# A change to a kernel

A Trainium2 kernel in Tile. Each change is traced through the code before it is run; then its result is given, and at the end why.

## The inputs

From the reference program:

~~~python
D_MODEL = 1024
BATCH = 1
SEQ = 512
DEPTH = 2
PLE_DIM = 256
HEAD_DIM = 128
MIX_WIDTH = D_MODEL
N_HEADS_A = MIX_WIDTH // (2 * HEAD_DIM)
A_QK_DIM = HEAD_DIM // 2
A_V_DIM = HEAD_DIM
N_HEADS_B = MIX_WIDTH // (2 * HEAD_DIM)
N_HEADS_C = MIX_WIDTH // HEAD_DIM
ROPE_THETA = 500000.0
ROPE_FRACTION = 4
QBLK = 128
DILATED_PATTERNS = ((128, 1), (512, 4), (2048, 16))
FORGET_BIAS_INIT = 2.0
RMS_EPS = 1e-6
N_EVEN = (DEPTH + 1) // 2
N_ODD = DEPTH // 2
A_QK_WIDTH = N_HEADS_A * 2 * A_QK_DIM
A_V_WIDTH = N_HEADS_A * A_V_DIM
B_WIDTH = N_HEADS_B * HEAD_DIM
EVEN_IN = 2 * A_QK_WIDTH + A_V_WIDTH + 3 * B_WIDTH + N_HEADS_B + MIX_WIDTH
ODD_IN = 4 * MIX_WIDTH
kernel_name = 'hybrid_diff_fox_dilated_block'
_drawn_inputs = setup_inputs
def setup_inputs(seed: int = 0) -> dict:
    key = jax.random.key(seed)
    ks = jax.random.split(key, 24)
    def nrm(k, shape, scale):
        return scale * jax.random.normal(k, shape, jnp.float32)
    def gain(k, shape):
        return 1.0 + 0.02 * jax.random.normal(k, shape, jnp.float32)
    positions = (jnp.arange(SEQ, dtype=jnp.int32)[None, :]
                 + jax.random.randint(ks[2], (BATCH, 1), 0, 1024, dtype=jnp.int32))
    return {
        'x': nrm(ks[0], (BATCH, SEQ, D_MODEL), 1.0),
        'p': nrm(ks[1], (DEPTH, BATCH, SEQ, PLE_DIM), 1.0),
        'positions': positions,
        'norm_g': gain(ks[3], (DEPTH, D_MODEL)),
        'w_in_even': nrm(ks[4], (N_EVEN, D_MODEL, EVEN_IN), D_MODEL ** -0.5),
        'b_forget': FORGET_BIAS_INIT + 0.1 * jax.random.normal(ks[5], (N_EVEN, N_HEADS_B), jnp.float32),
        'qn_a': gain(ks[6], (N_EVEN, A_QK_DIM)),
        'kn_a': gain(ks[7], (N_EVEN, A_QK_DIM)),
        'qn_b': gain(ks[8], (N_EVEN, HEAD_DIM)),
        'kn_b': gain(ks[9], (N_EVEN, HEAD_DIM)),
        'lam_q1': nrm(ks[10], (N_EVEN, A_QK_DIM), 0.1),
        'lam_k1': nrm(ks[11], (N_EVEN, A_QK_DIM), 0.1),
        'lam_q2': nrm(ks[12], (N_EVEN, A_QK_DIM), 0.1),
        'lam_k2': nrm(ks[13], (N_EVEN, A_QK_DIM), 0.1),
        'subln_g': gain(ks[14], (N_EVEN, A_V_DIM)),
        'w_out_even': nrm(ks[15], (N_EVEN, MIX_WIDTH, D_MODEL), MIX_WIDTH ** -0.5),
        'w_in_odd': nrm(ks[16], (N_ODD, D_MODEL, ODD_IN), D_MODEL ** -0.5),
        'qn_c': gain(ks[17], (N_ODD, HEAD_DIM)),
        'kn_c': gain(ks[18], (N_ODD, HEAD_DIM)),
        'w_out_odd': nrm(ks[19], (N_ODD, MIX_WIDTH, D_MODEL), MIX_WIDTH ** -0.5),
        'w_ple': nrm(ks[20], (DEPTH, PLE_DIM, D_MODEL), PLE_DIM ** -0.5),
        'w_ple_gate': nrm(ks[21], (DEPTH, D_MODEL, D_MODEL), D_MODEL ** -0.5),
    }
def setup_inputs(seed=0):
    import zlib
    import numpy as np
    out = dict(_drawn_inputs(seed))
    spreads = {}
    factors = {'norm_g': 4.44,
     'b_forget': 40.124,
     'qn_a': 8.0,
     'kn_a': 8.0,
     'qn_b': 8.0,
     'kn_b': 8.0,
     'lam_q1': 8.0,
     'lam_q2': 2.864,
     'subln_g': 8.0,
     'qn_c': 8.0,
     'kn_c': 8.0}
    for name, (base, spread) in spreads.items():
        noise = np.random.default_rng([zlib.crc32(name.encode()), seed]).standard_normal(out[name].shape)
        drawn = base * np.exp(spread * noise) if base else spread * noise
        out[name] = __import__('jax').numpy.asarray(drawn.astype(out[name].dtype))
    for name, factor in factors.items():
        out[name] = (out[name] * factor).astype(out[name].dtype)
    return out
~~~

## The kernel

This version passes the check below.

~~~python
import math
from collections import deque
from contextlib import ExitStack
import numpy as np
import concourse.bass as bass
import concourse.tile as tile
from concourse import mybir
from concourse.masks import make_identity
from concourse._compat import with_exitstack
F32 = mybir.dt.float32
F32R = mybir.dt.float32r
I32 = mybir.dt.int32
AF = mybir.ActivationFunctionType
OP = mybir.AluOpType
AX = mybir.AxisListType
P = 128
S = 512
D = 1024
NT = S // P
KS = D // P
EPS = 1e-6
BIG = 1e30
LAM_INIT = 0.2
PLE = 256
THETA = 500000.0
WBUFS = 6
RAWBUFS = 3
ARENA = 13
T2BUFS = 8
PBUFS = 4
PTBUFS = 3
@with_exitstack
def trunk_kernel(
    ctx: ExitStack,
    tc: tile.TileContext,
    x, p, positions, norm_g, w_in_even, b_forget, qn_a, kn_a, qn_b, kn_b,
    lam_q1, lam_k1, lam_q2, lam_k2, subln_g, w_out_even, w_in_odd, qn_c, kn_c,
    w_out_odd, w_ple, w_ple_gate, out,
):
    nc = tc.nc
    V, A, G, T = nc.vector, nc.scalar, nc.gpsimd, nc.tensor
    cpool = ctx.enter_context(tc.tile_pool(name="cpool", bufs=1))
    sb = ctx.enter_context(tc.tile_pool(name="sb", bufs=1))
    psum = ctx.enter_context(tc.tile_pool(name="psum", bufs=1, space=bass.MemoryType.PSUM))
    cnt = [0]
    def nm(s):
        cnt[0] += 1
        return f"{s}{cnt[0]}"
    def t2(shape=(P, 512), dt=F32):
        return sb.tile(list(shape), dt, tag="t2", bufs=T2BUFS, name=nm("t2_"))
    def sm(n=8):
        return sb.tile([P, 8], F32, tag="sm", bufs=24, name=nm("sm_"))[:, :n]
    def arena(shape, dt=F32):
        return sb.tile(list(shape), dt, tag="arena", bufs=ARENA, name=nm("ar_"))
    def psU(lab=""):
        return psum.tile([P, 512], F32, tag="U", bufs=3, name=nm("pu_" + lab))
    def psS():
        return psum.tile([P, 512], F32, tag="S", bufs=2, name=nm("ps_"))
    def psX():
        return psum.tile([P, 4, P], F32, tag="X", bufs=2, name=nm("px_"))
    def psO():
        return psum.tile([P, 512], F32, tag="O", bufs=1, name=nm("po_"))
    def const(shape, name, dt=F32):
        return cpool.tile(list(shape), dt, tag=name, name=name)
    A.preload_act_table_set("natural_log_exp_and_others")
    x2 = x[0]
    out2 = out[0]
    wie, wio = w_in_even[0], w_in_odd[0]
    consts = {}
    def bcast_row(row, n, tl):
        nc.sync.dma_start(out=tl, in_=row.rearrange("(o n) -> o n", o=1).broadcast_to((P, n)))
        return tl
    def column(row, name, reps=1):
        n = row.shape[0]
        tl = const([P, 1], name)
        for r in range(reps):
            nc.sync.dma_start(out=tl[r * n:(r + 1) * n, :], in_=row.rearrange("(n o) -> n o", o=1))
        return tl
    ident = const([P, P], "ident")
    make_identity(nc, ident)
    rcol = const([P, NT], "rcol")
    rcol2 = const([P, NT], "rcol2")
    rrow = const([P, 512], "rrow")
    onesd = const([P, P], "onesd")
    G.memset(onesd, 1.0 / P)
    gcols = const([P, 2, KS], "gcols")
    A.dma_start(out=gcols, in_=norm_g.rearrange("l (k q) -> q l k", q=P))
    def newton(y, ms, tmp):
        V.tensor_tensor(tmp, y, y, op=OP.mult)
        V.tensor_tensor(tmp, tmp, ms, op=OP.mult)
        V.tensor_scalar(tmp, tmp, -0.5, 1.5, op0=OP.mult, op1=OP.add)
        V.tensor_tensor(y, y, tmp, op=OP.mult)
    def rstd_small(ss, scale, w, y=None):
        ms = sm(w)
        V.tensor_scalar(ms, ss, scale, EPS, op0=OP.mult, op1=OP.add)
        y = sm(w) if y is None else y
        A.activation(y, ms, AF.Ln)
        A.activation(y, y, AF.Exp, scale=-0.5)
        tmp = sm(w)
        newton(y, ms, tmp)
        return y
    def split(hi, lo, src, gain=None):
        if gain is not None:
            A.activation(hi, src, AF.Copy, scale=gain)
            V.scalar_tensor_tensor(lo, src, gain, hi.bitcast(F32), op0=OP.mult, op1=OP.subtract)
            return
        A.activation(hi, src, AF.Copy)
        V.tensor_tensor(lo, src, hi.bitcast(F32), op=OP.subtract)
    def prep_slices(wap, ranges, nk, layer=None):
        tiles = [None] * (nk // 2)
        def mk(s):
            raw = sb.tile([P, 2, 512], F32, tag="raw", bufs=RAWBUFS, name=nm("raw"))
            o = 0
            for (c0, n) in ranges:
                nc.sync.dma_start(out=raw[:, :, o:o + n],
                                  in_=wap[s * 256:(s + 1) * 256, c0:c0 + n].rearrange("(k q) n -> q k n", q=P))
                o += n
            hi = sb.tile([P, 2, 512], F32R, tag="wh", bufs=WBUFS, name=nm("wh"))
            lo = sb.tile([P, 2, 512], F32R, tag="wl", bufs=WBUFS, name=nm("wl"))
            if layer is None:
                split(hi, lo, raw)
            else:
                for k in range(2):
                    split(hi[:, k, :], lo[:, k, :], raw[:, k, :], gcols[:, layer, 2 * s + k:2 * s + k + 1])
            tiles[s] = (hi, lo)
        return tiles, [lambda s=s: mk(s) for s in range(nk // 2)]
    def act_pair(n):
        return [[arena([P, 4, 512], F32R) for _ in range(2)] for _ in range(n)]
    def mm3(ps, lh, ll, rh, rl, first, last):
        T.matmul(ps, lh, rh, start=first, stop=False)
        T.matmul(ps, lh, rl, start=False, stop=False)
        T.matmul(ps, ll, rh, start=False, stop=last)
    def proj(ps, act, w, t, a=0, b=512):
        for k in range(KS):
            hi, lo = act[k // 4]
            wh, wl = w[k // 2]
            sl = slice(t * P, (t + 1) * P)
            mm3(ps, hi[:, k % 4, sl], lo[:, k % 4, sl], wh[:, k % 2, a:b], wl[:, k % 2, a:b],
                k == 0, k == KS - 1)
    def projT(ps, act, w, col, tok=slice(0, 512)):
        for k in range(KS):
            hi, lo = act[k // 4]
            wh, wl = w[k // 2]
            sl = slice(col, col + P)
            mm3(ps, wh[:, k % 2, sl], wl[:, k % 2, sl], hi[:, k % 4, tok], lo[:, k % 4, tok],
                k == 0, k == KS - 1)
    clock = [0]
    later = {}
    def defer(n, f):
        later.setdefault(clock[0] + n, []).append(f)
    def run_deferred():
        for f in later.pop(clock[0], []):
            f()
    def to_act(src, act, t):
        for a in range(2):
            px = psX()
            for b in range(4):
                T.transpose(px[:, b, :], src[:, (4 * a + b) * P:(4 * a + b + 1) * P], ident)
            hi, lo = act[a]
            split(hi[:, :, t * P:(t + 1) * P], lo[:, :, t * P:(t + 1) * P], px)
    def row_scale(t0, t1):
        px = psX()
        for t in range(t0, t1):
            diag = t2((P, P))
            V.tensor_single_scalar(diag, ident, rcol[:, t:t + 1], op=OP.mult)
            T.matmul(px[:, t, :], onesd, diag, start=True, stop=True)
        A.activation(rrow[:, t0 * P:t1 * P].rearrange("p (t n) -> p t n", n=P), px[:, t0:t1, :], AF.Copy,
                     scale=float(P))
    def setup_a():
        pos_i = const([P, NT], "pos_i", I32)
        nc.sync.dma_start(out=pos_i, in_=positions[0].rearrange("(t p) -> p t", p=P))
        gt, lmt = t2(), t2()
        ga_q = bcast_row(qn_a[0], 64, gt[:, 0:64])
        ga_k = bcast_row(kn_a[0], 64, gt[:, 64:128])
        gc_q = bcast_row(qn_c[0], 128, gt[:, 128:256])
        gc_k = bcast_row(kn_c[0], 128, gt[:, 256:384])
        lams = [bcast_row(v_[0], 64, lmt[:, 64 * i:64 * i + 64])
                for i, v_ in enumerate((lam_q1, lam_k1, lam_q2, lam_k2))]
        sc = {
            "aq": column(qn_a[0], "sc_aq", 2), "ak": column(kn_a[0], "sc_ak", 2),
            "bq": column(qn_b[0], "sc_bq"), "bk": column(kn_b[0], "sc_bk"),
            "cq": column(qn_c[0], "sc_cq"), "ck": column(kn_c[0], "sc_ck"),
        }
        subg = column(subln_g[0], "subg")
        bfc = const([P, 1], "bfc")
        G.memset(bfc, 0.0)
        for h in range(4):
            nc.sync.dma_start(out=bfc[32 * h:32 * h + 1, :], in_=b_forget[0:1, h:h + 1])
        causal = const([P, 512], "causal")
        G.memset(causal, 0.0)
        G.affine_select(out=causal, in_=causal, pattern=[[-1, 512]], compare_op=OP.is_ge,
                        fill=BIG, base=384, channel_multiplier=1)
        inv = np.exp((np.float32(-math.log(THETA)) * np.arange(16, dtype=np.float32)
                      / np.float32(16)).astype(np.float32)).astype(np.float32)
        posf = const([P, NT], "posf")
        G.tensor_copy(posf, pos_i)
        def axpb(o, a, m, b):
            G.tensor_scalar(o, a, float(m), float(b), op0=OP.mult, op1=OP.add)
        def gmul(o, a, b):
            G.tensor_tensor(o, a, b, op=OP.mult)
        def gadd(o, a, b):
            G.tensor_tensor(o, a, b, op=OP.add)
        ang, nn, hsq = t2((P, NT, 16)), t2((P, NT, 16)), t2((P, NT, 16))
        for j in range(16):
            axpb(ang[:, :, j], posf, inv[j], 0.0)
        TWO_PI = 2 * math.pi
        c1 = 6.28125
        c2 = float(np.float32(np.round((TWO_PI - c1) * 2**21) / 2**21))
        c3 = float(np.float32(TWO_PI - c1 - c2))
        MAGIC = 12582912.0
        axpb(nn, ang, 1.0 / TWO_PI, MAGIC)
        axpb(nn, nn, 1.0, -MAGIC)
        for c in (c1, c2, c3):
            axpb(hsq, nn, -c, 0.0)
            gadd(ang, ang, hsq)
        axpb(ang, ang, 0.5, 0.0)
        gmul(hsq, ang, ang)
        def series(first, last):
            acc = t2((P, NT, 16))
            axpb(acc, hsq, (-1.0) ** (last // 2) / math.factorial(last), 0.0)
            for n in range(last - 2, first, -2):
                axpb(acc, acc, 1.0, (-1.0) ** (n // 2) / math.factorial(n))
                gmul(acc, acc, hsq)
            axpb(acc, acc, 1.0, 1.0)
            return acc
        sh = series(1, 15)
        gmul(sh, sh, ang)
        ch = series(0, 16)
        sint, cost = const([P, NT, 16], "sint"), const([P, NT, 16], "cost")
        gmul(sint, sh, ch)
        axpb(sint, sint, 2.0, 0.0)
        gmul(cost, sh, sh)
        axpb(cost, cost, -2.0, 1.0)
        def rope_tables(half, gq, gk, name):
            rot = 2 * half
            cs, sn = (cost, sint) if half == 16 else (cost[:, :, 0:16:2], sint[:, :, 0:16:2])
            cg = const([P, NT, 2, rot], name + "c")
            sg = const([P, NT, 2, rot], name + "s")
            for i, g in enumerate((gq, gk)):
                g1 = g[:, None, 0:half].to_broadcast([P, NT, half])
                g2 = g[:, None, half:rot].to_broadcast([P, NT, half])
                gmul(cg[:, :, i, 0:half], cs, g1)
                gmul(cg[:, :, i, half:rot], cs, g2)
                gmul(sg[:, :, i, half:rot], sn, g1)
                gmul(sg[:, :, i, 0:half], sn, g2)
                axpb(sg[:, :, i, 0:half], sg[:, :, i, 0:half], -1.0, 0.0)
            return cg, sg
        tabA = rope_tables(8, ga_q, ga_k, "tabA")
        tabC = rope_tables(16, gc_q, gc_k, "tabC")
        for key, f, rot, reps in (("aq", -(64 ** -0.5), 16, 2), ("ak", 1.0, 16, 2),
                                  ("bq", -(128 ** -0.5), 0, 1), ("bk", 1.0, 0, 1),
                                  ("cq", -(128 ** -0.5), 32, 1), ("ck", 1.0, 32, 1)):
            if f != 1.0:
                axpb(sc[key], sc[key], f, 0.0)
            if rot:
                for r in range(reps):
                    G.memset(sc[key][64 * r:64 * r + rot, :], f)
        axpb(subg, subg, 1.0 - LAM_INIT, 0.0)
        lam = const([P, 1], "lam")
        lt = sm(4)
        for i in range(2):
            jk = t2((P, 64))
            V.tensor_tensor_reduce(out=jk, in0=lams[2 * i], in1=lams[2 * i + 1], scale=1.0, scalar=0.0,
                                   op0=OP.mult, op1=OP.add, accum_out=lt[:, i:i + 1])
            A.activation(lt[:, 2 + i:3 + i], lt[:, i:i + 1], AF.Exp)
        V.tensor_tensor(lam, lt[:, 2:3], lt[:, 3:4], op=OP.subtract)
        V.tensor_single_scalar(lam, lam, LAM_INIT, op=OP.add)
        consts.update(sc=sc, subg=subg, bfc=bfc, causal=causal, tabA=tabA, tabC=tabC, lam=lam)
    def setup_c():
        causal = consts["causal"]
        biasc = sb.tile([P, 512], F32, tag="ckb", bufs=1, name="biasc")
        di = t2((P, 512), I32)
        G.iota(di, pattern=[[-1, 512]], base=384 + 512, channel_multiplier=1)
        mult = t2()
        tmi = t2((P, 512), I32)
        tmf = t2()
        V.tensor_single_scalar(tmi, di, 3, op=OP.bitwise_and)
        V.tensor_copy(tmf, tmi)
        V.tensor_single_scalar(mult, tmf, 0.0, op=OP.is_equal)
        tmi = t2((P, 512), I32)
        V.tensor_single_scalar(tmi, di, 15, op=OP.bitwise_and)
        tmf = t2()
        V.tensor_copy(tmf, tmi)
        V.scalar_tensor_tensor(mult, tmf, 0.0, mult, op0=OP.is_equal, op1=OP.add)
        tmf = t2()
        V.tensor_copy(tmf, di)
        V.scalar_tensor_tensor(mult, tmf, float(512 + 128), mult, op0=OP.is_le, op1=OP.add)
        V.tensor_single_scalar(biasc, mult, 2.0, op=OP.is_equal)
        V.tensor_single_scalar(biasc, biasc, -math.log(2.0), op=OP.mult)
        V.tensor_single_scalar(tmf, mult, 3.0, op=OP.is_equal)
        V.scalar_tensor_tensor(biasc, tmf, -math.log(3.0), biasc, op0=OP.mult, op1=OP.add)
        V.tensor_single_scalar(tmf, mult, 0.0, op=OP.is_equal)
        V.scalar_tensor_tensor(biasc, tmf, BIG, biasc, op0=OP.mult, op1=OP.add)
        V.tensor_tensor(biasc, biasc, causal, op=OP.add)
        consts["biasc"] = biasc
    def qk_post(ps, qk, t, kind):
        ng = 8 if kind == "a" else 4
        w = 512 // ng
        raw = t2()
        A.activation(raw, ps, AF.Copy)
        sq = t2()
        A.activation(sq, ps, AF.Square)
        ss = sm(ng)
        V.tensor_reduce(ss, sq.rearrange("p (g w) -> p g w", w=w), axis=AX.X, op=OP.add)
        if kind != "b":
            cg, sg = consts["tabA"] if kind == "a" else consts["tabC"]
            rot = cg.shape[-1]
            half = rot // 2
            hg = ng // 2
            v4 = raw.rearrange("p (i g w) -> p i g w", i=2, w=w)
            tt = t2((P, 2, 2, hg, rot))
            for i in range(2):
                x12 = v4[:, i, :, 0:rot]
                def tb(tab, a, b):
                    return tab[:, t, i, None, a:b].to_broadcast([P, hg, b - a])
                G.tensor_tensor(tt[:, 1, i, :, 0:half], v4[:, i, :, half:rot], tb(sg, 0, half), op=OP.mult)
                G.tensor_tensor(tt[:, 1, i, :, half:rot], v4[:, i, :, 0:half], tb(sg, half, rot), op=OP.mult)
                G.tensor_tensor(tt[:, 0, i, :, :], x12, tb(cg, 0, rot), op=OP.mult)
                G.tensor_tensor(x12, tt[:, 0, i, :, :], tt[:, 1, i, :, :], op=OP.add)
        V.tensor_single_scalar(ss, ss, rcol2[:, t:t + 1], op=OP.mult)
        y = rstd_small(ss, 1.0 / w, ng)
        V.tensor_single_scalar(y, y, rcol[:, t:t + 1], op=OP.mult)
        rg = raw.rearrange("p (g w) -> p g w", w=w)
        V.tensor_tensor(rg, rg, y[:, :, None].to_broadcast([P, ng, w]), op=OP.mult)
        def finish():
            px = psX()
            for b in range(4):
                T.transpose(px[:, b, :], raw[:, b * P:(b + 1) * P], ident)
            for i, s_ in enumerate((consts["sc"][kind + "q"], consts["sc"][kind + "k"])):
                hi, lo = (q_[:, i, :, t * P:(t + 1) * P] for q_ in qk)
                split(hi, lo, px[:, 2 * i:2 * i + 2, :], s_)
        defer(2, finish)
    queue = deque()
    credit = [0.0]
    def attend(rate):
        credit[0] = min(credit[0] + rate, 2.0 * rate)
        ends = []
        while queue and credit[0] > 0 and queue[0][0] <= clock[0]:
            _, cost, stage = queue.popleft()
            credit[0] -= cost
            ends.append(stage())
        return ends
    def scores(qk, hh, p0, pn, i, bias, pt):
        n = P * (i + 1)
        ps = psS()
        (qh, kh), (ql, kl) = ((q_[p0:p0 + pn, 0, hh, i * P:(i + 1) * P], q_[p0:p0 + pn, 1, hh, 0:n]) for q_ in qk)
        mm3(ps[:, :n], qh, ql, kh, kl, True, True)
        st_ = sm(3)
        V.tensor_tensor_reduce(out=pt, in0=ps[:, :n], in1=bias, scale=1.0, scalar=BIG,
                               op0=OP.add, op1=OP.min, accum_out=st_[:, 0:1])
        A.activation(pt, pt, AF.Exp, bias=st_[:, 0:1], scale=-1.0, accum_out=st_[:, 1:2])
        return st_
    def head_steps(kind, hh, qk, v, vcol, fin, first, extra=None):
        box = {}
        def ptile():
            return sb.tile([P, 512], F32, tag="P", bufs=PBUFS, name=nm("P"))
        def step(i):
            n = P * (i + 1)
            off = 384 - P * i
            if kind == "b":
                ck, cq, h = extra
                if i == 0:
                    box["ck"] = t2()
                    G.partition_broadcast(box["ck"], ck[32 * h:32 * h + 1, :])
                bt = t2()
                V.scalar_tensor_tensor(bt[:, :n], box["ck"][:, :n], cq[:, i, h:h + 1],
                                       consts["causal"][:, off:512], op0=OP.subtract, op1=OP.add)
                bias = bt[:, :n]
            else:
                bias = consts["causal" if kind == "a" else "biasc"][:, off:512]
            p1 = ptile()[:, :n]
            if kind == "a":
                p2 = ptile()[:, :n]
                s1 = scores(qk, hh, 0, 64, i, bias, p1)
                s2 = scores(qk, hh, 64, 64, i, bias, p2)
            else:
                s1 = scores(qk, hh, 0, P, i, bias, p1)
            def end():
                V.reciprocal(s1[:, 2:3], s1[:, 1:2])
                if kind == "a":
                    V.reciprocal(s2[:, 2:3], s2[:, 1:2])
                    V.tensor_tensor(s2[:, 2:3], s2[:, 2:3], consts["lam"], op=OP.mult)
                    G.tensor_scalar(p2, p2, s2[:, 2:3], 0.0, op0=OP.mult, op1=OP.add)
                    V.scalar_tensor_tensor(p1, p1, s1[:, 2:3], p2, op0=OP.mult, op1=OP.subtract)
                else:
                    G.tensor_scalar(p1, p1, s1[:, 2:3], 0.0, op0=OP.mult, op1=OP.add)
                defer(1, stage2)
            def stage2():
                px = psX()
                for j in range(i + 1):
                    T.transpose(px[:, j, :], p1[:, j * P:(j + 1) * P], ident)
                pt = sb.tile([P, 4, P], F32, tag="pt", bufs=PTBUFS, name=nm("pt"))
                A.activation(pt[:, :i + 1, :], px[:, :i + 1, :], AF.Copy)
                defer(1, lambda: stage3(pt))
            def stage3(pt):
                if i == 0:
                    box["o"] = psO()
                po = box["o"]
                for j in range(i + 1):
                    T.matmul(po[:, i * P:(i + 1) * P], v[:, j, vcol:vcol + P], pt[:, j, :],
                             start=(j == 0), stop=(j == i))
                if i == 3:
                    if kind == "a":
                        finish_a(po)
                    else:
                        A.activation(fin, po, AF.Copy)
            return end
        def finish_a(po):
            oc = t2()
            A.activation(oc, po, AF.Copy)
            sq = t2()
            A.activation(sq, oc, AF.Square)
            def rest():
                pm = psS()
                T.matmul(pm, onesd, sq, start=True, stop=True)
                ms = sq
                V.tensor_single_scalar(ms, pm, EPS, op=OP.add)
                y = t2()
                A.activation(y, ms, AF.Ln)
                A.activation(y, y, AF.Exp, scale=-0.5)
                def last():
                    tmp = t2()
                    newton(y, ms, tmp)
                    V.scalar_tensor_tensor(fin, oc, consts["subg"], y, op0=OP.mult, op1=OP.mult)
                defer(1, last)
            defer(1, rest)
        for i in range(4):
            cost = (i + 1) * (0.76 if kind == "a" else 0.55)
            queue.append((first[i], cost, lambda i=i: step(i)))
    jobs = []
    def add_chunk(wap, ranges, nk, units, rate=0.0, layer=None):
        jobs.append((wap, ranges, nk, units, rate, layer))
    def slot(main, prefetch, rate):
        run_deferred()
        ends = attend(rate)
        for f in prefetch:
            f()
        for f in ends:
            f()
        main()
        clock[0] += 1
    def run_jobs():
        first = start0()
        preps = [prep_slices(*j[:3], j[5]) for j in jobs]
        preps[0] = (first, [])
        for n, job in enumerate(jobs):
            nxt = list(preps[n + 1][1]) if n + 1 < len(jobs) else []
            us = job[3](preps[n][0])
            for i, u in enumerate(us):
                k = -(-len(nxt) // (len(us) - i))
                slot(u, nxt[:k], job[4])
                nxt = nxt[k:]
        while later:
            run_deferred()
            clock[0] += 1
    st = {}
    def start0():
        act = act_pair(2)
        tiles, prep = prep_slices(*jobs[0][:3], jobs[0][5])
        xin = [arena([P, 2, D]) for _ in range(2)]
        xt = [xin[t // 2][:, t % 2, :] for t in range(NT)]
        ss = sm(NT)
        for t in range(NT):
            for a in range(2):
                nc.sync.dma_start(out=xt[t][:, a * 512:(a + 1) * 512],
                                  in_=x2[t * P:(t + 1) * P, a * 512:(a + 1) * 512])
            to_act(xt[t], act, t)
            prep[t]()
        def stats():
            for t in range(NT):
                jk = sb.tile([P, D], F32, tag="raw", bufs=RAWBUFS, name=nm("jk"))
                A.activation(jk, xt[t], AF.Square, accum_out=ss[:, t:t + 1])
            rstd_small(ss, 1.0 / D, NT, rcol)
            V.tensor_tensor(rcol2, rcol, rcol, op=OP.mult)
            defer(2, lambda: row_scale(0, NT))
        st["act"] = act
        st["stats"] = stats
        return tiles
    def v_units(key, then=None):
        def units(w):
            vt = arena([P, NT, 512])
            st[key] = vt
            def u(t):
                ps = psU("v")
                proj(ps, st["act"], w, t)
                if "stats" in st:
                    st.pop("stats")()
                A.activation(vt[:, t, :], ps, AF.Copy, scale=rcol[:, t:t + 1])
                if then is not None and t == 0:
                    then()
            return [lambda t=t: u(t) for t in range(NT)]
        return units
    def qk_units(kind, heads, vkey, okey):
        def units(w):
            qk = [arena([P, 2, 2, 512], F32R) for _ in range(2)]
            first = []
            def u(t):
                ps = psU()
                proj(ps, st["act"], w, t)
                qk_post(ps, qk, t, kind)
                if t == 0:
                    if okey not in st:
                        st[okey] = arena([P, 4, 512])
                    first.extend(clock[0] + 3 + i for i in range(4))
                    for hh, h in enumerate(heads):
                        ex = (st["ck"], st["cq"], h) if kind == "b" else None
                        head_steps(kind, hh, qk, st[vkey], h * P, st[okey][:, h, :], first, ex)
            return [lambda t=t: u(t) for t in range(NT)]
        return units
    def f_unit(w):
        def u():
            ps = psU()
            for k in range(KS):
                hi, lo = st["act"][k // 4]
                wh, wl = w
                mm3(ps, wh[:, k, :], wl[:, k, :], hi[:, k % 4, :], lo[:, k % 4, :], k == 0, k == KS - 1)
            xx = t2()
            V.tensor_tensor(xx, ps, rrow, op=OP.mult)
            V.tensor_scalar(xx, xx, consts["bfc"], None, op0=OP.add)
            ab = t2()
            V.scalar_tensor_tensor(ab, xx, -1.0, xx, op0=OP.mult, op1=OP.min)
            e = t2()
            A.activation(e, ab, AF.Exp)
            uu = t2()
            V.tensor_single_scalar(uu, e, 1.0, op=OP.add)
            ln = t2()
            A.activation(ln, uu, AF.Ln)
            V.tensor_single_scalar(ab, uu, 1.0, op=OP.subtract)
            V.tensor_tensor(e, e, ab, op=OP.subtract)
            ru = t2()
            A.activation(ru, ln, AF.Exp, scale=-1.0)
            V.tensor_tensor(e, e, ru, op=OP.mult)
            V.tensor_tensor(ln, ln, e, op=OP.add)
            V.scalar_tensor_tensor(xx, xx, 0.0, ln, op0=OP.min, op1=OP.subtract)
            V.memset(uu, 1.0)
            ck = sb.tile([P, 512], F32, tag="ckb", bufs=1, name="ck")
            V.tensor_tensor_scan(ck, uu, xx, 0.0, op0=OP.mult, op1=OP.add)
            cq = const([P, NT, 4], "cq")
            st["ck"], st["cq"] = ck, cq
            def fin():
                px = psX()
                for i in range(NT):
                    T.transpose(px[:, i, :], ck[:, i * P:(i + 1) * P], ident)
                V.tensor_copy(cq, px[:, :, 0:P:32])
            defer(3, fin)
        return u
    def f_prep():
        raw = const([P, KS, 4], "wfraw")
        nc.sync.dma_start(out=raw, in_=wie[:, 3072:3076].rearrange("(k q) n -> q k n", q=P))
        z = sb.tile([P, KS, P], F32, tag="raw", bufs=RAWBUFS, name=nm("wfz"))
        G.memset(z, 0.0)
        V.tensor_tensor(z[:, :, 0:P:32], raw, gcols[:, 0, :, None].to_broadcast([P, KS, 4]), op=OP.mult)
        hi = sb.tile([P, KS, P], F32R, tag="wh", bufs=WBUFS, name=nm("wh"))
        lo = sb.tile([P, KS, P], F32R, tag="wl", bufs=WBUFS, name=nm("wl"))
        split(hi, lo, z)
        return hi, lo
    def sigmoid_of(z):
        e = t2()[:, :z.shape[-1]]
        A.activation(e, z, AF.Abs)
        A.activation(e, e, AF.Exp, scale=-1.0)
        A.activation(e, e, AF.Ln, bias=1.0)
        V.scalar_tensor_tensor(e, z, 0.0, e, op0=OP.min, op1=OP.subtract)
        A.activation(e, e, AF.Exp)
        return e
    def z_units(gi, okey):
        def units(w):
            def u(hh):
                if "mix" not in st:
                    st["mix"] = []
                if len(st["mix"]) == gi:
                    st["mix"].extend(act_pair(1))
                ps = psU()
                projT(ps, st["act"], w, hh * P)
                z = t2()
                V.tensor_tensor(z, ps, rrow, op=OP.mult)
                e = sigmoid_of(z)
                V.tensor_tensor(e, z, e, op=OP.mult)
                m = z
                G.tensor_tensor(m, e, st[okey][:, hh, :], op=OP.mult)
                hi, lo = st["mix"][gi]
                split(hi[:, hh, :], lo[:, hh, :], m)
            return [lambda hh=hh: u(hh) for hh in range(4)]
        return units
    def joined(act, j):
        hi, lo = act[j // 4]
        o = t2()
        G.tensor_tensor(o, hi[:, j % 4, :].bitcast(F32), lo[:, j % 4, :].bitcast(F32), op=OP.add)
        return o
    def out_units(l, c):
        def units(w):
            if c == 0:
                st["hT"] = []
            def u(t):
                if t == 0:
                    st["hT"].extend(act_pair(1))
                j = 4 * c + t
                res = joined(st["act"], j)
                ps = psU("o")
                projT(ps, st["mix"], w, t * P)
                V.tensor_tensor(res, ps, res, op=OP.add)
                hi, lo = st["hT"][c]
                split(hi[:, t, :], lo[:, t, :], res)
                if l:
                    if j == 0:
                        st["h1"] = [arena([P, 2, D]) for _ in range(2)]
                    def rows():
                        px = psX()
                        for q in range(NT):
                            T.transpose(px[:, q, :], res[:, q * P:(q + 1) * P], ident)
                        for a, h1 in enumerate(st["h1"]):
                            A.activation(h1[:, :, j * P:(j + 1) * P], px[:, 2 * a:2 * a + 2, :], AF.Copy)
                    defer(1, rows)
            return [lambda t=t: u(t) for t in range(4)]
        return units
    def p_prep(l):
        raw = sb.tile([P, NT, PLE], F32, tag="raw", bufs=RAWBUFS, name=nm("praw"))
        nc.sync.dma_start(out=raw, in_=p[l, 0].rearrange("(t q) n -> q t n", q=P))
        pT = arena([P, 2, 2, 512], F32R)
        st["pT"] = pT
        def tr():
            for k in range(2):
                px = psX()
                for t in range(NT):
                    T.transpose(px[:, t, :], raw[:, t, k * P:(k + 1) * P], ident)
                pxf = px.rearrange("p a b -> p (a b)")
                split(pT[:, 0, k, :], pT[:, 1, k, :], pxf)
        defer(1, tr)
    def ple(pp, w, t, a, b):
        wh, wl = w
        pT = st["pT"]
        sl = slice(t * P, (t + 1) * P)
        for k in range(2):
            ph, pl, vh, vl = pT[:, 0, k], pT[:, 1, k], wh[:, k], wl[:, k]
            if st["layer"] == 0:
                mm3(pp, vh[:, sl], vl[:, sl], ph[:, a:b], pl[:, a:b], k == 0, k == 1)
            else:
                mm3(pp, ph[:, sl], pl[:, sl], vh[:, a:b], vl[:, a:b], k == 0, k == 1)
    def combine(pp, e, res):
        V.tensor_tensor(e, pp, e, op=OP.mult)
        V.tensor_tensor(res, res, e, op=OP.add)
    HALVES = ((0, 256), (256, 512))
    def gate0_units(c):
        def units(w):
            wp_t, wp_f = prep_slices(w_ple[0], [(c * 512, 512)], 2)
            def finish(h2, t, a, b):
                hi, lo = st["next"][c]
                split(hi[:, t, a:b], lo[:, t, a:b], h2)
                ssum = consts["ssum"][:, a:b]
                if c + t == 0:
                    A.activation(ssum, h2, AF.Square)
                    return
                last = c + t == 4
                if last and a == 0:
                    st["sqlast"] = t2()
                sq = st["sqlast"][:, a:b] if last else t2()
                A.activation(sq, h2, AF.Square)
                if not last:
                    G.tensor_tensor(ssum, ssum, sq, op=OP.add)
            def stats1():
                parts = [consts["ssum"], st["sqlast"]]
                px = psX()
                for t in range(NT):
                    for i, q in enumerate(parts):
                        T.matmul(px[:, t, 0:1], q[:, t * P:(t + 1) * P], onesd[:, 0:1], start=(i == 0), stop=(i == 1))
                rstd_small(px[:, :, 0], float(P) / D, NT, rcol)
                V.tensor_tensor(rcol2, rcol, rcol, op=OP.mult)
                defer(2, lambda: row_scale(0, NT))
            def u(t):
                if t == 0:
                    wp_f[0]()
                    if c == 0:
                        st["next"] = []
                        st["layer"] = 0
                        consts["ssum"] = sb.tile([P, 512], F32, tag="P", bufs=PBUFS, name=nm("ssum"))
                    st["next"].extend(act_pair(1))
                res = joined(st["hT"], 4 * c + t)
                if c + t == 4:
                    pp = psS()
                    ple(pp, wp_t[0], t, 0, 512)
                    for a, b in HALVES:
                        ps = psU("g")
                        projT(ps[:, :b - a], st["hT"], w, t * P, slice(a, b))
                        combine(pp[:, a:b], sigmoid_of(ps[:, :b - a]), res[:, a:b])
                        finish(res[:, a:b], t, a, b)
                    st["act"] = st["next"]
                    defer(1, stats1)
                    return
                ps = psU("g")
                projT(ps, st["hT"], w, t * P)
                e = sigmoid_of(ps)
                def rest():
                    pp = psS()
                    ple(pp, wp_t[0], t, 0, 512)
                    combine(pp, e, res)
                    finish(res, t, 0, 512)
                defer(1, rest)
            return [lambda t=t: u(t) for t in range(4)]
        return units
    def sigmoid1(z):
        e = t2()[:, :z.shape[-1]]
        A.activation(e, z, AF.Sigmoid)
        return e
    def gate1_units(c):
        def units(w):
            wp_t, wp_f = prep_slices(w_ple[1], [(c * 512, 512)], 2)
            def finish(pp, e, t, a, b):
                res = st["h1"][t // 2][:, t % 2, c * 512 + a:c * 512 + b]
                combine(pp, e, res)
                nc.sync.dma_start(out=out2[t * P:(t + 1) * P, c * 512 + a:c * 512 + b], in_=res)
            def u(t):
                if t == 0:
                    wp_f[0]()
                    st["layer"] = 1
                if c == 1 and t == NT - 1:
                    pp = psS()
                    ple(pp, wp_t[0], t, 0, 512)
                    for a, b in HALVES:
                        ps = psU("g")
                        proj(ps[:, :b - a], st["hT"], w, t, a, b)
                        finish(pp[:, a:b], sigmoid1(ps[:, :b - a]), t, a, b)
                    return
                ps = psU("g")
                proj(ps, st["hT"], w, t)
                e = sigmoid1(ps)
                def rest():
                    pp = psS()
                    ple(pp, wp_t[0], t, 0, 512)
                    finish(pp, e, t, 0, 512)
                defer(1, rest)
            return [lambda t=t: u(t) for t in range(NT)]
        return units
    def qk_r(q0, k0, pr):
        return [(q0 + pr * 256, 256), (k0 + pr * 256, 256)]
    RA, RB, RC = 2.6, 2.2, 2.2
    add_chunk(wie, [(1024, 512)], KS, v_units("va", setup_a), layer=0)
    add_chunk(wie, qk_r(0, 512, 0), KS, qk_units("a", (0, 1), "va", "oa"), RA, layer=0)
    def last_a(units):
        def un(w):
            fw = f_prep()
            return units(w) + [f_unit(fw)]
        return un
    add_chunk(wie, qk_r(0, 512, 1), KS, last_a(qk_units("a", (2, 3), "va", "oa")), RA, layer=0)
    add_chunk(wie, [(2560, 512)], KS, v_units("vb"), RA, layer=0)
    add_chunk(wie, qk_r(1536, 2048, 0), KS, qk_units("b", (0, 1), "vb", "ob"), RB, layer=0)
    add_chunk(wie, qk_r(1536, 2048, 1), KS, qk_units("b", (2, 3), "vb", "ob"), RB, layer=0)
    add_chunk(wie, [(3076, 512)], KS, z_units(0, "oa"), RB, layer=0)
    add_chunk(wie, [(3588, 512)], KS, z_units(1, "ob"), RB, layer=0)
    def tail(l):
        wo = (w_out_even if l == 0 else w_out_odd)[0]
        def withp(units):
            def un(w):
                us = units(w)
                p_prep(l)
                return us
            return un
        add_chunk(wo, [(0, 512)], KS, out_units(l, 0), 9.0)
        add_chunk(wo, [(512, 512)], KS, withp(out_units(l, 1)))
        for c in range(2):
            add_chunk(w_ple_gate[l], [(c * 512, 512)], KS, (gate1_units if l else gate0_units)(c))
    tail(0)
    def reset(units):
        def un(w):
            for k_ in ("mix", "oa", "ob"):
                st.pop(k_, None)
            return units(w)
        return un
    add_chunk(wio, [(2048, 512)], KS, reset(v_units("va", setup_c)), layer=1)
    add_chunk(wio, qk_r(0, 1024, 0), KS, qk_units("c", (0, 1), "va", "oa"), RC, layer=1)
    add_chunk(wio, qk_r(0, 1024, 1), KS, qk_units("c", (2, 3), "va", "oa"), RC, layer=1)
    add_chunk(wio, [(2560, 512)], KS, v_units("vb"), RC, layer=1)
    add_chunk(wio, qk_r(512, 1536, 0), KS, qk_units("c", (0, 1), "vb", "ob"), RC, layer=1)
    add_chunk(wio, qk_r(512, 1536, 1), KS, qk_units("c", (2, 3), "vb", "ob"), RC, layer=1)
    add_chunk(wio, [(3072, 512)], KS, z_units(0, "oa"), RC, layer=1)
    add_chunk(wio, [(3584, 512)], KS, z_units(1, "ob"), RC, layer=1)
    tail(1)
    run_jobs()
_INS = ["x", "p", "positions", "norm_g", "w_in_even", "b_forget", "qn_a", "kn_a", "qn_b", "kn_b",
        "lam_q1", "lam_k1", "lam_q2", "lam_k2", "subln_g", "w_out_even", "w_in_odd", "qn_c", "kn_c",
        "w_out_odd", "w_ple", "w_ple_gate"]
_OUTS = [((1, 512, 1024), "float32")]
def kernel(**inputs):
    import numpy as _np
    import concourse.bacc as _bacc
    import concourse.tile as _tile
    from concourse import mybir as _mybir
    from concourse.bass_utils import run_bass_kernel_spmd as _run
    nc = _bacc.Bacc("TRN2", target_bir_lowering=False, num_devices=1)
    arrays, args = {}, []
    for name in _INS:
        a = _np.ascontiguousarray(inputs[name])
        arrays[f"in_{name}_dram"] = a
        args.append(nc.dram_tensor(f"in_{name}_dram", a.shape, _mybir.dt.from_np(a.dtype), kind="ExternalInput").ap())
    for i, (shape, dtype) in enumerate(_OUTS):
        dt = _mybir.dt.from_np(_np.dtype(dtype))
        args.append(nc.dram_tensor(f"out_{i}_dram", shape, dt, kind="ExternalOutput").ap())
    with _tile.TileContext(nc) as tc:
        trunk_kernel(tc, *args)
    r = _run(nc, [arrays], core_ids=[0])
    got = tuple(r.results[0][f"out_{i}_dram"] for i in range(len(_OUTS)))
    return got[0]
~~~

## The check

Each version is built for the chip and then run in the instruction-level simulator with its race detector on. The run must end, and the outputs must be finite and agree with the reference within bounds. A version can fail by a data race, a semaphore race, a deadlock, NaN or inf, wrong values, a read of memory that it has not written, or a refusal by the build. The simulator fills memory that was never written with NaN and refuses most reads of bytes that still belong to an earlier tile. Tile gives a tile its slot at its first write; tiles of one tag take their slots in the order in which the code first writes them, while other ready work may be reordered; a deadlock over slots is found when the kernel is built. The race detector takes semaphore waits and drains, with what follows from them, as order. Queue order serves between TensorE's matmuls and transposes, except in the row-tile case below; on another engine it does not order a compute instruction's write after an earlier compute instruction's read, whatever the distance. It also counts as data races, when nothing orders them, two engines on one PSUM bank and 32-partition quadrant, reads included; two matmuls from different row tiles of one tiling mode into one bank and quadrant; and two Pool instructions in which different Q7 cores both read or both write the same 16 partitions, the cores being counted from each operand's start partition. A wait on an engine's compute instruction covers its earlier compute instructions. Most reads of SBUF or PSUM bytes last written under another tensor's name are refused, padding included.

## Change 1, to the kernel above

~~~diff
--- before.py
+++ after.py
@@ -512,10 +512,18 @@
             ps = psU()
             for k in range(KS):
                 hi, lo = st["act"][k // 4]
-                wh, wl = w
-                mm3(ps, wh[:, k, :], wl[:, k, :], hi[:, k % 4, :], lo[:, k % 4, :], k == 0, k == KS - 1)
+                T.matmul(ps, w[:, k, :], hi[:, k % 4, :], start=(k == 0), stop=False)
+                T.matmul(ps, w[:, k, :], lo[:, k % 4, :], start=False, stop=(k == KS - 1))
+            fr = t2()
+            A.activation(fr, ps, AF.Copy)
             xx = t2()
-            V.tensor_tensor(xx, ps, rrow, op=OP.mult)
+            G.memset(xx, 0.0)
+            for h in range(4):
+                G.dma_start(out=xx[32 * h:32 * h + 1, :], in_=fr[32 * h + 1:32 * h + 2, :])
+            defer(1, lambda: rest(fr, xx))
+        def rest(fr, xx):
+            V.tensor_tensor(xx, fr, xx, op=OP.add)
+            V.tensor_tensor(xx, xx, rrow, op=OP.mult)
             V.tensor_scalar(xx, xx, consts["bfc"], None, op0=OP.add)
             ab = t2()
             V.scalar_tensor_tensor(ab, xx, -1.0, xx, op0=OP.mult, op1=OP.min)
@@ -542,18 +550,22 @@
                 for i in range(NT):
                     T.transpose(px[:, i, :], ck[:, i * P:(i + 1) * P], ident)
                 V.tensor_copy(cq, px[:, :, 0:P:32])
-            defer(3, fin)
+            defer(2, fin)
         return u
     def f_prep():
         raw = const([P, KS, 4], "wfraw")
         nc.sync.dma_start(out=raw, in_=wie[:, 3072:3076].rearrange("(k q) n -> q k n", q=P))
+        hi, lo = const([P, KS, 4], "wfh", F32R), const([P, KS, 4], "wfl")
+        V.tensor_tensor(raw, raw, gcols[:, 0, :, None].to_broadcast([P, KS, 4]), op=OP.mult)
+        A.activation(hi, raw, AF.Copy)
+        V.tensor_tensor(lo, raw, hi.bitcast(F32), op=OP.subtract)
         z = sb.tile([P, KS, P], F32, tag="raw", bufs=RAWBUFS, name=nm("wfz"))
         G.memset(z, 0.0)
-        V.tensor_tensor(z[:, :, 0:P:32], raw, gcols[:, 0, :, None].to_broadcast([P, KS, 4]), op=OP.mult)
-        hi = sb.tile([P, KS, P], F32R, tag="wh", bufs=WBUFS, name=nm("wh"))
-        lo = sb.tile([P, KS, P], F32R, tag="wl", bufs=WBUFS, name=nm("wl"))
-        split(hi, lo, z)
-        return hi, lo
+        V.tensor_copy(z[:, :, 0:P:32], hi.bitcast(F32))
+        V.tensor_copy(z[:, :, 1:P:32], lo)
+        w = sb.tile([P, KS, P], F32R, tag="wh", bufs=WBUFS, name=nm("wh"))
+        A.activation(w, z, AF.Copy)
+        return w
     def sigmoid_of(z):
         e = t2()[:, :z.shape[-1]]
         A.activation(e, z, AF.Abs)
@@ -594,6 +606,8 @@
                 if t == 0:
                     st["hT"].extend(act_pair(1))
                 j = 4 * c + t
+                if l == 0 and j == 2:
+                    setup_c()
                 res = joined(st["act"], j)
                 ps = psU("o")
                 projT(ps, st["mix"], w, t * P)
@@ -731,7 +745,9 @@
         return units
     def qk_r(q0, k0, pr):
         return [(q0 + pr * 256, 256), (k0 + pr * 256, 256)]
-    RA, RB, RC = 2.6, 2.2, 2.2
+    RA = 2.6
+    RB = 2.2
+    RC = 2.2
     add_chunk(wie, [(1024, 512)], KS, v_units("va", setup_a), layer=0)
     add_chunk(wie, qk_r(0, 512, 0), KS, qk_units("a", (0, 1), "va", "oa"), RA, layer=0)
     def last_a(units):
@@ -764,7 +780,7 @@
                 st.pop(k_, None)
             return units(w)
         return un
-    add_chunk(wio, [(2048, 512)], KS, reset(v_units("va", setup_c)), layer=1)
+    add_chunk(wio, [(2048, 512)], KS, reset(v_units("va")), layer=1)
     add_chunk(wio, qk_r(0, 1024, 0), KS, qk_units("c", (0, 1), "va", "oa"), RC, layer=1)
     add_chunk(wio, qk_r(0, 1024, 1), KS, qk_units("c", (2, 3), "va", "oa"), RC, layer=1)
     add_chunk(wio, [(2560, 512)], KS, v_units("vb"), RC, layer=1)
~~~

### Trace

1. The diff, hunk by hunk.
 - `f_unit`, `u`: the three-product `mm3` becomes two matmuls per k on one packed weight `w`, into a "U" bank. New t2 tile `fr` takes the PSUM copy, and `xx` is zeroed and filled by four one-row DMAs. The rest of the arithmetic moves to `rest(fr, xx)`, deferred by one slot.
 - `fin`: `defer(3, fin)` becomes `defer(2, fin)`.
 - `f_prep`: new constants "wfh" and "wfl", one "raw" tile `z`, one "wh" tile, and no "wl" tile.
 - `out_units`: `setup_c()` is called at l == 0, j == 2. It uses tags "ckb" and t2.
 - `RA`, `RB`, `RC` go on three lines with unchanged values.
 - The layer-1 `v_units("va")` loses its `setup_c` callback.

2. Packed weights. `V.tensor_copy(z[:, :, 0:P:32], hi.bitcast(F32))` and `z[:, :, 1:P:32]` fill columns 0, 32, 64, 96 and 1, 33, 65, 97. After the two matmuls, PSUM row 32h holds w_hi·(hi+lo) and row 32h+1 holds w_lo·(hi+lo). The DMA moves row 32h+1 of `fr` to row 32h of `xx`, and `xx = fr + xx` gives the total at row 32h. The term lo·lo is added, which helps accuracy. `z` is fully zeroed before the strided writes, so nothing unwritten is read. Start is set at k = 0 only and stop at k = 7 of the second product, so the group is whole. Values close.

3. Engines. `fr` leaves PSUM through ScalarE. The DMA source and destination are both SBUF, dtypes are equal, and each row is contiguous. GpSimd touches only SBUF. `G.memset(xx)` and the four DMAs write overlapping bytes of one tile, and Tile tracks these dependencies. Legal.

4. Timing of `fin`. `u` runs at clock c, and `rest` at c+1 inside `run_deferred`, after that clock's list was popped. `defer(2, fin)` therefore lands on c+3, as before. `st["ck"]` and `st["cq"]` are set at c+1. Their first user, the "b" `qk_units`, starts four `vb` slots later, at c+5. Closed.

5. Does `setup_c` take the single "ckb" slot too early? The last reader of `ck` is `G.partition_broadcast` at i == 0 of head 3. By clock, "b" chunks start at 17 and 21, z chunks at 25 and 29, and out at 33, so j == 2 falls on 35. Head 3's steps are consumed around clock 28 to 29 at rate 2.2, and `z_units(1, "ob")` needs `ob` complete before clock 33 anyway. The readers precede `biasc` in the code. Closed.

6. The t2 tag, 8 slots. `fr` and `xx` now live across a slot boundary, and five more tiles are first written at clock c+1. Which other t2 tiles are live there? The schedule must be run by hand.
 - Chunk 1: clocks 0 to 3, rate 0. Chunk 2: clocks 4 to 7, with `first` = [7, 8, 9, 10] for heads 0 and 1. Chunk 3: clocks 8 to 12, with `f_unit` at 12 and `first` = [11, ...] for heads 2 and 3.
 - Credit, capped at 5.2, costs 0.76·(i+1). Clock 7: 5.2, h0 i0, then h0 i1 waits for 8. Clock 8: h0 i1. Clock 9: h0 i2. Clock 10: 5.2 − 3.04 = 2.16 after h0 i3, then h1 i0 leaves 1.40 and h1 i1 leaves −0.12. Clock 11: 2.48, h1 i2 leaves 0.20, h1 i3 leaves −2.84. Clock 12: −0.24, none.
 - A step at clock s has `stage2` at s+1 and `stage3` at s+2. So `finish_a` of head 0 runs at clock 12, its `rest` at 13 and `last` at 14. `finish_a` of head 1 runs at 13, its `rest` at 14 and `last` at 15.

7. The list for clock 13, in append order: `finish` of the t = 3 `raw` (deferred in clock 11's main); then, from clock 12's `run_deferred`, head 0's `rest` and h1's `stage3` for i2 and i3, the last of which runs `finish_a`; then the f `rest`, deferred by clock 12's main. So the f `rest` comes after both heads' writes.

8. Live t2 tiles on entering the f `rest`: oc0, sq0, y0 (head 0), oc1, sq1 (head 1), fr, xx: seven. `raw` is released by `finish`.
 - `ms = sq` keeps sq0 alive until `newton(y, ms, tmp)` in `last`. oc0 is read by the final op of `last`. That work first needs `tmp = t2()` at clock 14. oc1 and sq1 wait for head 1's `rest` and `last`, where y1 and another `tmp` are allotted. All of these first writes come later in the code.

9. Inside the f `rest`: `V.tensor_tensor(xx, fr, xx, op=OP.add)` frees `fr`, leaving six. `ab` makes seven. `e` makes eight, which is the whole tag. Next is `V.tensor_single_scalar(uu, e, 1.0, op=OP.add)`, the first write of `uu`, needing a ninth.
 - Can any of the eight be freed first? `xx` is used by the min and the scan after `uu`. `ab` is rewritten from `uu`. `e` is used in `e - ab` after `uu`. oc0, sq0 and y0 wait for `tmp`, which must be first written after `uu`. oc1 and sq1 wait for y1, also after `uu`. None can be freed, so this is a cycle.

10. Cross-check on the old code with the same method, at clock 12's main: oc0, sq0 and raw (t = 3) are live, plus xx, ab, e, uu, ln: exactly eight. `ru` comes after the last use of `ab`, so it takes that slot. The count fits, agreeing with the passing run. The one-slot delay frees raw but adds y0, oc1 and sq1, two more net.

11. Could reordering rescue it? First writes of one tag keep code order, so `tmp` of head 0 cannot overtake `uu`. The cycle does not depend on timing.

12. Remaining places: the rate lines change nothing. `setup_c` at j == 2 peaks at a few t2 tiles (di, mult, tmi, tmf), each releasable. The constants add 256 bytes per partition.

13. Forecast: the t2 tag runs out at `uu` on every schedule, and the slot wait closes on itself while the kernel is being built. The values, the DMA rows and the `ckb` reuse all hold, so the deadlock is the first and only fault expected.

Verdict before the run: it deadlocks (chance of passing: 4 in 100).

### Result

The version deadlocked.

~~~text
DeadlockException: Deadlock detected!
Tile t2_247_1369 (needed by I-1370, InstTensorScalarPtr from kernel.py::533) is waiting for a slot of tag 't2' of pool 'sb' (bufs=8); all of that tag's slots are held by t2_229_1289, t2_230_1291, t2_238_1329, t2_242_1348, t2_243_1358, t2_244_1360, t2_245_1365, t2_246_1367.
Tile P315_1667 (needed by I-1680, InstCustomDveAnt from kernel.py::349) is waiting for a slot of tag 'P' of pool 'sb' (bufs=4); all of that tag's slots are held by P281_1509, P302_1634, P308_1650, P314_1666.
Tile wh369_1923 (needed by I-1925, InstActivation from kernel.py::104) is waiting for a slot of tag 'wh' of pool 'sb' (bufs=6); all of that tag's slots are held by wh269_1435, wh288_1528, wh297_1594, wh321_1685, wh341_1774, wh356_1853.
Tile raw424_2166 (needed by I-2167, InstDMACopy from kernel.py::115) is waiting for a slot of tag 'raw' of pool 'sb' (bufs=3); all of that tag's slots are held by raw368_1920, raw386_2000, raw406_2086.
Tile pu_389_2011 (needed by I-2012, InstMatmult from kernel.py::130) is waiting for a slot of tag 'U' of pool 'psum' (bufs=3); all of that tag's slots are held by pu_343_1785, pu_358_1859, pu_371_1929.
If the tiles on a line above must be live at the same time, raise bufs= for their tag or give some of them another tag.
  line 812, in kernel: with _tile.TileContext(nc) as tc:
~~~

## Trying a fix

Steps 7 to 9 found it: t2_247 is `uu`, refused because eight tiles hold tag 't2' (bufs=8): `oc`, `sq`, `y` of head 0, `oc`, `sq` of head 1, `xx`, `ab`, `e`. The `defer(1, ...)` of `rest` must land after both heads' `last`, at clock 16.

~~~diff
--- before.py
+++ after.py
@@ -521,5 +521,5 @@
             for h in range(4):
                 G.dma_start(out=xx[32 * h:32 * h + 1, :], in_=fr[32 * h + 1:32 * h + 2, :])
-            defer(1, lambda: rest(fr, xx))
+            defer(4, lambda: rest(fr, xx))
         def rest(fr, xx):
             V.tensor_tensor(xx, fr, xx, op=OP.add)
~~~

At clock 16 `rest` comes before head 2's `finish_a`, heads 0 and 1 are done, and its t2 peak is about five. Holding `fr` and `xx` longer brings clock 14 to exactly eight at head 0's `tmp`, after which four are freed. `ck` is set at 16 and read in clock 17's main; `fin` runs at 18, before the first b step at 20. The remaining risk is a fault elsewhere that the deadlock hid. Chance of passing: 85 in 100.

The patched version passed the check.

The run confirms that moving `rest` clears the deadlock and that the check finds no second fault behind it; the patched version was not run on a chip. The patch cures the fault, keeps the whole change, and gives up three slots of lead for `ck`, with `fr` and `xx` held longer. "must land after both heads' `last`" is too strong: by recount `defer(3, ...)`, before head 1's `last`, would peak at eight (not run).

## Why change 1 failed

The rule, as stated with the check, is that tiles of one tag are first written in code order, so a release that needs a later first write of the same tag cannot help an earlier one. Before the change, the softplus work ran inside `u`, ahead of head 0's `rest` and head 1's `finish_a`, so their three tiles did not count and the peak of eight fitted.

On a chip. The build stops while the instructions are being ordered, so no program exists and nothing reaches a chip.

The trace in hindsight. Steps 7 to 9 decided it, and the eight holders they name are the eight in the message. The credits of step 6 and the old count of eight in step 10 recompute as written. The patched version's pass bears out the forecast of step 13 that nothing else was at fault: the packed weights, the row DMAs and the new place of `setup_c()` ran with it.

To carry over. When a change moves or adds a block that allots tiles of a shared tag, list the tiles of that tag live at the new point, including those of other deferred work ahead of it, and check whether their releases need first writes that come later in the code.
